# Landing semaphores of the small parameter tables: the loads on the SP queue and the PE waits ahead of the parameter transposes

A Trainium2 kernel in raw Bass, reviewed for correctness before it was run.

## The reference

~~~python
import math
import jax
import jax.numpy as jnp
from jax import lax
import numpy as np
D_MODEL = 1024
BATCH = 1
SEQ = 256
DEPTH = 2
MEM_LEN = 256
HEAD_DIM = 128
A_HEADS = 8
B_HEADS = 8
A_WIDTH = A_HEADS * HEAD_DIM
B_WIDTH = B_HEADS * HEAD_DIM
EVEN_WIDTH = A_WIDTH + B_WIDTH
EVEN_IN = 3 * A_WIDTH + 3 * B_WIDTH + EVEN_WIDTH
C_WIDTH = D_MODEL
C_BLOCKS = 8
C_BLOCK_DIM = C_WIDTH // C_BLOCKS
CONV_WIDTH = 4
RG_C = 8.0
D_HEADS = 8
D_WIDTH = D_HEADS * HEAD_DIM
ODD_WIDTH = C_WIDTH + D_WIDTH
ODD_IN = C_WIDTH + 3 * D_WIDTH + ODD_WIDTH
HGRN_CHUNK = 32
RET_CHUNK = 64
MOBA_BLOCK = 256
MOBA_TOPK = 3
MOBA_QCHUNK = 16
ROPE_THETA = 500000.0
ROPE_DIM = HEAD_DIM // 4
RET_THETA = 10000.0
XA_HEADS = 4
XA_HEAD_DIM = 128
XA_WIDTH = XA_HEADS * XA_HEAD_DIM
N_EVEN = (DEPTH + 1) // 2
N_ODD = DEPTH // 2
EPS = 1e-6
kernel_name = 'hybrid_hgrn2_moba_rglru_retention'
def rms_norm(x, gain):
    xf = x.astype(jnp.float32)
    y = xf * lax.rsqrt(jnp.mean(xf * xf, axis=-1, keepdims=True) + EPS)
    return (y * gain.astype(jnp.float32)).astype(x.dtype)
def head_rms_norm(o, gain):
    H, d = o.shape[-2:]
    y = o * lax.rsqrt(jnp.mean(o * o, axis=-1, keepdims=True) + EPS)
    return y * gain.astype(jnp.float32).reshape(H, d)
def head_group_norm(o, gain, bias):
    H, d = o.shape[-2:]
    mu = jnp.mean(o, axis=-1, keepdims=True)
    var = jnp.mean(jnp.square(o - mu), axis=-1, keepdims=True)
    y = (o - mu) * lax.rsqrt(var + EPS)
    return y * gain.astype(jnp.float32).reshape(H, d) + bias.astype(jnp.float32).reshape(H, d)
def rotary(x, pos, rot_dim, theta):
    half = rot_dim // 2
    inv = theta ** (-jnp.arange(half, dtype=jnp.float32) / half)
    ang = pos.astype(jnp.float32)[..., None] * inv
    cos = jnp.cos(ang)[:, :, None, :]
    sin = jnp.sin(ang)[:, :, None, :]
    xf = x.astype(jnp.float32)
    x1, x2, rest = xf[..., :half], xf[..., half:rot_dim], xf[..., rot_dim:]
    out = jnp.concatenate([x1 * cos - x2 * sin, x2 * cos + x1 * sin, rest], axis=-1)
    return out.astype(x.dtype)
def chunk_state_scan(decay, u):
    def step(s, inp):
        dec, uc = inp
        return dec * s + uc, s
    s0 = jnp.zeros(u.shape[:2] + u.shape[3:], u.dtype)
    _, s_prev = lax.scan(step, s0, (jnp.moveaxis(decay, 2, 0), jnp.moveaxis(u, 2, 0)))
    return jnp.moveaxis(s_prev, 0, 2)
def hgrn2_chunked(q, f_logit, i, lb):
    B, S, H, d = q.shape
    n = S // HGRN_CHUNK
    def to_chunks(t):
        return t.astype(jnp.float32).reshape(B, n, HGRN_CHUNK, H, d).transpose(0, 3, 1, 2, 4)
    lbb = lb.astype(jnp.float32)[None, :, None, None, :]
    f = lbb + (1.0 - lbb) * jax.nn.sigmoid(to_chunks(f_logit))
    k = 1.0 - f
    qc, vc = to_chunks(q), to_chunks(i)
    b = jnp.cumsum(jnp.log(f), axis=3)
    b_last = b[:, :, :, -1:, :]
    q_dec = qc * jnp.exp(b)
    k_inv = k * jnp.exp(-b)
    k_end = k * jnp.exp(b_last - b)
    causal = jnp.tril(jnp.ones((HGRN_CHUNK, HGRN_CHUNK), bool))
    att = jnp.where(causal, jnp.einsum('bhncd,bhnsd->bhncs', q_dec, k_inv), 0.0)
    o_intra = jnp.einsum('bhncs,bhnsv->bhncv', att, vc)
    u = jnp.einsum('bhnsd,bhnsv->bhndv', k_end, vc)
    decay = jnp.exp(b_last[:, :, :, 0, :])[..., None]
    s_prev = chunk_state_scan(decay, u)
    o_inter = jnp.einsum('bhncd,bhndv->bhncv', q_dec, s_prev)
    return (o_intra + o_inter).transpose(0, 2, 3, 1, 4).reshape(B, S, H, d)
def moba_attention(q, k, v):
    B, S, H, d = q.shape
    nb = -(-S // MOBA_BLOCK)
    s_pad = nb * MOBA_BLOCK
    n_sel = min(MOBA_TOPK, nb - 1)
    n_chunks = s_pad // MOBA_QCHUNK
    scale = d ** -0.5
    def to_bhsd(t):
        t = t.astype(jnp.float32).transpose(0, 2, 1, 3)
        return jnp.pad(t, ((0, 0), (0, 0), (0, s_pad - S), (0, 0)))
    q, k, v = to_bhsd(q), to_bhsd(k), to_bhsd(v)
    k_blocks = k.reshape(B, H, nb, MOBA_BLOCK, d)
    v_blocks = v.reshape(B, H, nb, MOBA_BLOCK, d)
    if n_sel > 0:
        k_mean = jnp.mean(k_blocks, axis=3)
        gate = jnp.einsum('bhsd,bhnd->bhsn', q, k_mean)
        q_block = jnp.arange(s_pad) // MOBA_BLOCK
        fully_past = jnp.arange(nb)[None, :] < q_block[:, None]
        gate = jnp.where(fully_past, gate, -jnp.inf)
        top_val, top_idx = lax.top_k(gate, n_sel)
        sel_valid = jnp.isfinite(top_val)
    else:
        top_idx = jnp.zeros((B, H, s_pad, 0), jnp.int32)
        sel_valid = jnp.zeros((B, H, s_pad, 0), bool)
    def per_chunk(t):
        return jnp.moveaxis(t.reshape(B, H, n_chunks, MOBA_QCHUNK, *t.shape[3:]), 2, 0)
    b_ix = jnp.arange(B)[:, None, None, None]
    h_ix = jnp.arange(H)[None, :, None, None]
    n_gather = n_sel * MOBA_BLOCK
    def attend(args):
        c, qc, idx, valid = args
        start = c * MOBA_QCHUNK
        own = start // MOBA_BLOCK
        k_own = lax.dynamic_slice_in_dim(k, own * MOBA_BLOCK, MOBA_BLOCK, axis=2)
        v_own = lax.dynamic_slice_in_dim(v, own * MOBA_BLOCK, MOBA_BLOCK, axis=2)
        q_pos = start + jnp.arange(MOBA_QCHUNK)
        k_pos = own * MOBA_BLOCK + jnp.arange(MOBA_BLOCK)
        s_own = jnp.einsum('bhqd,bhjd->bhqj', qc, k_own) * scale
        s_own = jnp.where(k_pos[None, :] <= q_pos[:, None], s_own, -jnp.inf)
        k_sel = k_blocks[b_ix, h_ix, idx]
        v_sel = v_blocks[b_ix, h_ix, idx]
        s_sel = jnp.einsum('bhqd,bhqnjd->bhqnj', qc, k_sel) * scale
        s_sel = jnp.where(valid[..., None], s_sel, -jnp.inf)
        p = jax.nn.softmax(jnp.concatenate([s_sel.reshape(B, H, MOBA_QCHUNK, n_gather), s_own], axis=-1), axis=-1)
        p_sel = p[..., :n_gather].reshape(B, H, MOBA_QCHUNK, n_sel, MOBA_BLOCK)
        p_own = p[..., n_gather:]
        return jnp.einsum('bhqnj,bhqnjd->bhqd', p_sel, v_sel) + jnp.einsum('bhqj,bhjd->bhqd', p_own, v_own)
    out = lax.map(attend, (jnp.arange(n_chunks), per_chunk(q), per_chunk(top_idx), per_chunk(sel_valid)))
    out = jnp.moveaxis(out, 0, 2).reshape(B, H, s_pad, d)[:, :, :S]
    return out.transpose(0, 2, 1, 3)
def rglru_branch(cx, conv_w, conv_b, wa, ba, wx, bx, lam):
    B, S, C = cx.shape
    xc = lax.conv_general_dilated(cx, conv_w[:, None, :], window_strides=(1,),
                                  padding=[(CONV_WIDTH - 1, 0)],
                                  dimension_numbers=('NWC', 'WIO', 'NWC'),
                                  feature_group_count=C)
    xf = xc.astype(jnp.float32) + conv_b.astype(jnp.float32)
    xb = xf.reshape(B, S, C_BLOCKS, C_BLOCK_DIM)
    r = jax.nn.sigmoid(jnp.einsum('bshi,hij->bshj', xb, wa.astype(jnp.float32)).reshape(B, S, C) + ba.astype(jnp.float32))
    ig = jax.nn.sigmoid(jnp.einsum('bshi,hij->bshj', xb, wx.astype(jnp.float32)).reshape(B, S, C) + bx.astype(jnp.float32))
    log_a = -RG_C * r * jax.nn.softplus(-lam.astype(jnp.float32))
    a = jnp.exp(log_a)
    u = jnp.sqrt(-jnp.expm1(2.0 * log_a)) * ig * xf
    def combine(left, right):
        a1, b1 = left
        a2, b2 = right
        return a1 * a2, a2 * b1 + b2
    _, h = lax.associative_scan(combine, (a, u), axis=1)
    return h
def retention_chunked(q, k, v, pos):
    B, S, H, d = q.shape
    n = S // RET_CHUNK
    q = rotary(q, pos, d, RET_THETA)
    k = rotary(k, pos, d, RET_THETA)
    def to_chunks(t):
        return t.astype(jnp.float32).reshape(B, n, RET_CHUNK, H, d).transpose(0, 3, 1, 2, 4)
    qc, kc, vc = to_chunks(q), to_chunks(k) * (d ** -0.5), to_chunks(v)
    log_g = jnp.log(1.0 - 2.0 ** (-5.0 - jnp.arange(H, dtype=jnp.float32)))
    idx = jnp.arange(RET_CHUNK, dtype=jnp.float32)
    diff = idx[:, None] - idx[None, :]
    dmask = jnp.where(diff >= 0, jnp.exp(jnp.maximum(diff, 0.0) * log_g[:, None, None]), 0.0)
    att = jnp.einsum('bhncd,bhnsd->bhncs', qc, kc) * dmask[None, :, None]
    o_intra = jnp.einsum('bhncs,bhnsv->bhncv', att, vc)
    q_dec = qc * jnp.exp((idx + 1.0)[None, :] * log_g[:, None])[None, :, None, :, None]
    k_end = kc * jnp.exp((RET_CHUNK - 1.0 - idx)[None, :] * log_g[:, None])[None, :, None, :, None]
    u = jnp.einsum('bhnsd,bhnsv->bhndv', k_end, vc)
    chunk_decay = jnp.broadcast_to(jnp.exp(RET_CHUNK * log_g)[None, :, None, None, None], (1, H, n, 1, 1))
    s_prev = chunk_state_scan(chunk_decay, u)
    o_inter = jnp.einsum('bhncd,bhndv->bhncv', q_dec, s_prev)
    return (o_intra + o_inter).transpose(0, 2, 3, 1, 4).reshape(B, S, H, d)
def even_mixer(xn, pos, lb, w_in, hgrn_gain, w_out):
    B, S, _ = xn.shape
    h = jnp.einsum('bsd,de->bse', xn, w_in)
    splits = np.cumsum([A_WIDTH] * 3 + [B_WIDTH] * 3).tolist()
    aq, af, ai, bq, bk, bv, z = jnp.split(h, splits, axis=-1)
    def heads(t):
        return t.reshape(B, S, -1, HEAD_DIM)
    oa = hgrn2_chunked(heads(aq), heads(af), heads(ai), lb.reshape(A_HEADS, HEAD_DIM))
    oa = head_rms_norm(oa, hgrn_gain)
    ob = moba_attention(rotary(heads(bq), pos, ROPE_DIM, ROPE_THETA),
                        rotary(heads(bk), pos, ROPE_DIM, ROPE_THETA), heads(bv))
    y = jnp.concatenate([oa.reshape(B, S, A_WIDTH), ob.reshape(B, S, B_WIDTH)], axis=-1).astype(xn.dtype)
    y = y * jax.nn.silu(z)
    return jnp.einsum('bse,ed->bsd', y, w_out)
def odd_mixer(xn, pos, w_in, conv_w, conv_b, wa, ba, wx, bx, lam, ret_gain, ret_bias, w_out):
    B, S, _ = xn.shape
    h = jnp.einsum('bsd,de->bse', xn, w_in)
    splits = np.cumsum([C_WIDTH] + [D_WIDTH] * 3).tolist()
    cx, dq, dk, dv, z = jnp.split(h, splits, axis=-1)
    oc = rglru_branch(cx, conv_w, conv_b, wa, ba, wx, bx, lam)
    def heads(t):
        return t.reshape(B, S, D_HEADS, HEAD_DIM)
    od = head_group_norm(retention_chunked(heads(dq), heads(dk), heads(dv), pos), ret_gain, ret_bias)
    y = jnp.concatenate([oc, od.reshape(B, S, D_WIDTH)], axis=-1).astype(xn.dtype)
    y = y * jax.nn.silu(z)
    return jnp.einsum('bse,ed->bsd', y, w_out)
def memory_cross_attention(xn, mem, mem_gain, wq, wkv, wo):
    B, S, _ = xn.shape
    M = mem.shape[1]
    mn = rms_norm(mem, mem_gain)
    q = jnp.einsum('bsd,de->bse', xn, wq).reshape(B, S, XA_HEADS, XA_HEAD_DIM)
    kv = jnp.einsum('bmd,de->bme', mn, wkv)
    k, v = jnp.split(kv, 2, axis=-1)
    k = k.reshape(B, M, XA_HEADS, XA_HEAD_DIM)
    v = v.reshape(B, M, XA_HEADS, XA_HEAD_DIM)
    s = jnp.einsum('bqhd,bkhd->bhqk', q.astype(jnp.float32), k.astype(jnp.float32)) * (XA_HEAD_DIM ** -0.5)
    p = jax.nn.softmax(s, axis=-1)
    o = jnp.einsum('bhqk,bkhd->bqhd', p, v.astype(jnp.float32)).reshape(B, S, XA_WIDTH).astype(xn.dtype)
    return jnp.einsum('bse,ed->bsd', o, wo)
def setup_inputs(seed: int = 0) -> dict:
    key = jax.random.key(seed)
    ks = jax.random.split(key, 26)
    def w(k, shape, fan_in, scale=1.0):
        return jax.random.normal(k, shape, jnp.float32) * (scale * fan_in ** -0.5)
    def gain(k, shape):
        return 1.0 + 0.02 * jax.random.normal(k, shape, jnp.float32)
    def small(k, shape):
        return 0.02 * jax.random.normal(k, shape, jnp.float32)
    x = jax.random.normal(ks[0], (BATCH, SEQ, D_MODEL), jnp.float32)
    mem = jax.random.normal(ks[1], (BATCH, MEM_LEN, D_MODEL), jnp.float32)
    offsets = jax.random.randint(ks[2], (BATCH, 1), 0, 4096, dtype=jnp.int32)
    positions = (jnp.arange(SEQ, dtype=jnp.int32)[None, :] + offsets).astype(jnp.int32)
    u = jax.random.uniform(ks[16], (N_ODD, C_WIDTH), jnp.float32, minval=0.9, maxval=0.999)
    a0 = u ** (1.0 / RG_C)
    lam = jnp.log(a0) - jnp.log1p(-a0)
    return {
        'x': x,
        'mem': mem,
        'positions': positions,
        'hgrn_lb_logits': 0.5 * jax.random.normal(ks[3], (DEPTH + 1, A_WIDTH), jnp.float32),
        'ev_norm': gain(ks[4], (N_EVEN, D_MODEL)),
        'ev_w_in': w(ks[5], (N_EVEN, D_MODEL, EVEN_IN), D_MODEL),
        'ev_hgrn_gain': gain(ks[6], (N_EVEN, A_WIDTH)),
        'ev_w_out': w(ks[7], (N_EVEN, EVEN_WIDTH, D_MODEL), EVEN_WIDTH),
        'od_norm': gain(ks[8], (N_ODD, D_MODEL)),
        'od_w_in': w(ks[9], (N_ODD, D_MODEL, ODD_IN), D_MODEL),
        'od_conv_w': w(ks[10], (N_ODD, CONV_WIDTH, C_WIDTH), CONV_WIDTH),
        'od_conv_b': small(ks[11], (N_ODD, C_WIDTH)),
        'od_rg_wa': w(ks[12], (N_ODD, C_BLOCKS, C_BLOCK_DIM, C_BLOCK_DIM), C_BLOCK_DIM),
        'od_rg_ba': small(ks[13], (N_ODD, C_WIDTH)),
        'od_rg_wx': w(ks[14], (N_ODD, C_BLOCKS, C_BLOCK_DIM, C_BLOCK_DIM), C_BLOCK_DIM),
        'od_rg_bx': small(ks[15], (N_ODD, C_WIDTH)),
        'od_rg_lambda': lam,
        'od_ret_gain': gain(ks[17], (N_ODD, D_WIDTH)),
        'od_ret_bias': small(ks[18], (N_ODD, D_WIDTH)),
        'od_w_out': w(ks[19], (N_ODD, ODD_WIDTH, D_MODEL), ODD_WIDTH),
        'xa_norm': gain(ks[20], (DEPTH, D_MODEL)),
        'xa_mem_norm': gain(ks[21], (DEPTH, D_MODEL)),
        'xa_wq': w(ks[22], (DEPTH, D_MODEL, XA_WIDTH), D_MODEL),
        'xa_wkv': w(ks[23], (DEPTH, D_MODEL, 2 * XA_WIDTH), D_MODEL),
        'xa_wo': w(ks[24], (DEPTH, XA_WIDTH, D_MODEL), XA_WIDTH),
        'final_norm': gain(ks[25], (D_MODEL,)),
    }
def reference(x, mem, positions, hgrn_lb_logits, ev_norm, ev_w_in, ev_hgrn_gain, ev_w_out,
              od_norm, od_w_in, od_conv_w, od_conv_b, od_rg_wa, od_rg_ba, od_rg_wx, od_rg_bx,
              od_rg_lambda, od_ret_gain, od_ret_bias, od_w_out,
              xa_norm, xa_mem_norm, xa_wq, xa_wkv, xa_wo, final_norm):
    lb_all = jnp.cumsum(jax.nn.softmax(hgrn_lb_logits.astype(jnp.float32), axis=0), axis=0)
    for layer in range(DEPTH):
        if layer % 2 == 0:
            e = layer // 2
            x = x + even_mixer(rms_norm(x, ev_norm[e]), positions, lb_all[layer],
                               ev_w_in[e], ev_hgrn_gain[e], ev_w_out[e])
        else:
            o = layer // 2
            x = x + odd_mixer(rms_norm(x, od_norm[o]), positions, od_w_in[o], od_conv_w[o], od_conv_b[o],
                              od_rg_wa[o], od_rg_ba[o], od_rg_wx[o], od_rg_bx[o], od_rg_lambda[o],
                              od_ret_gain[o], od_ret_bias[o], od_w_out[o])
        x = x + memory_cross_attention(rms_norm(x, xa_norm[layer]), mem, xa_mem_norm[layer],
                                       xa_wq[layer], xa_wkv[layer], xa_wo[layer])
    return rms_norm(x, final_norm)
_drawn_inputs = setup_inputs
def setup_inputs(seed=0):
    import zlib
    import numpy as np
    out = dict(_drawn_inputs(seed))
    spreads = {}
    factors = {'ev_hgrn_gain': 5.115,
     'od_norm': 3.588,
     'od_rg_ba': 22.831,
     'od_rg_bx': 8.0,
     'od_ret_gain': 8.0,
     'od_ret_bias': 8.0,
     'xa_norm': 8.0,
     'xa_mem_norm': 8.0,
     'final_norm': 7.824}
    for name, (base, spread) in spreads.items():
        noise = np.random.default_rng([zlib.crc32(name.encode()), seed]).standard_normal(out[name].shape)
        drawn = base * np.exp(spread * noise) if base else spread * noise
        out[name] = jnp.asarray(drawn.astype(out[name].dtype))
    for name, factor in factors.items():
        out[name] = (out[name] * factor).astype(out[name].dtype)
    return out
~~~

## The kernel before

This version failed with a semaphore race:

~~~text
SemaphoreRace: PE (I-2596) waits for semaphore $118 prm_landed >= 32, which can be met by SP (I-57) (incremented it to 16), SP (I-58) (incremented it to 32) and also by SP (I-68) (incremented it to 176), SP (I-69) (incremented it to 192): on hardware the wait may pass after either.
~~~

Parts that the change does not touch are left out, as marked.

~~~python
from contextlib import ExitStack
import numpy as np
import concourse.bass as bass
from concourse import mybir
F32 = mybir.dt.float32
F32R = mybir.dt.float32r
I32 = mybir.dt.int32
ALU = mybir.AluOpType
ACT = mybir.ActivationFunctionType
AX_X = mybir.AxisListType.X
P = 128
S = 256
D = 1024
KC = D // P
T = S // P
HG = 4
EPS = 1e-6
HGRN_CHUNK = 32
NCH = S // HGRN_CHUNK
RG_C = 8.0
SCALE = float(P) ** -0.5
NEG = -1e30
FAR = 1e6
ROUND = 1.5 * 2.0 ** 23
TWO_PI_A = 6.28125
TWO_PI_B = float(np.float32(round((2 * np.pi - TWO_PI_A) * 2.0 ** 20) / 2.0 ** 20))
TWO_PI_C = float(2 * np.pi - TWO_PI_A - TWO_PI_B)
PI_IN = 3.1415925
PARAM_ROWS = [("ev_norm", 8), ("hgrn_lb_logits", 24), ("od_rg_lambda", 8), ("ev_hgrn_gain", 8), ("od_norm", 8),
              ("od_conv_w", 32), ("od_conv_b", 8), ("od_rg_ba", 8), ("od_rg_bx", 8), ("od_ret_gain", 8),
              ("od_ret_bias", 8), ("xa_norm", 16), ("xa_mem_norm", 16)]
N_EARLY = 40
PARAM_AT, N_ROWS = {}, 0
for _name, _rows in PARAM_ROWS:
    PARAM_AT[_name] = N_ROWS
    N_ROWS += _rows
C_INV_RET, C_INV_MOBA, C_SIGN_RET, C_SIGN_MOBA, C_LOG_G, N_CONST = 0, 1, 2, 3, 4, 12
SLABS = []
for _g in range(2):
    SLABS += [("A", "f", "F", _g), ("A", "i", "T", _g), ("A", "q", "F", _g), ("A", "z", "F", _g)]
for _g in range(2):
    SLABS += [("B", "q", "F", _g), ("B", "k", "F", _g), ("B", "v", "T", _g), ("B", "z", "F", _g)]
SLABS += [("OUT0", (0, 0), "T", 0), ("OUT0", (0, 1), "T", 0), ("OUT0", (1, 0), "T", 0), ("OUT0", (1, 1), "T", 0)]
SLABS += [("XA0", "k", "F", 0), ("XA0", "q", "F", 0), ("XA0", "v", "T", 0), ("XA0", "o", "W", 0), ("XA1", "k", "F", 0)]
for _g in range(2):
    SLABS += [("C", "x", "F", _g), ("C", "z", "F", _g)]
for _g in range(2):
    SLABS += [("D", "q", "F", _g), ("D", "k", "F", _g), ("D", "v", "T", _g), ("D", "z", "F", _g)]
SLABS += [("OUT1", (0, 0), "T", 0), ("OUT1", (0, 1), "T", 0), ("OUT1", (1, 0), "T", 0), ("OUT1", (1, 1), "T", 0)]
SLABS += [("XA1", "v", "T", 0), ("XA1", "q", "F", 0), ("XA1", "o", "W", 0)]
NSLAB = len(SLABS)
def slab(stage, part, g=0):
    return [n for n, s in enumerate(SLABS) if s[0] == stage and s[1] == part and s[3] == g][0]
TURN = {}
_t = 0
for _n, (_stage, _part, _kind, _g) in enumerate(SLABS):
    if _stage[:3] == "OUT" and _part[0] == 1:
        TURN[_n] = TURN[_n - 2]
    else:
        TURN[_n] = _t
        _t += 2 if _kind == "W" or (_stage[:2] == "XA" and _part == "q") else 1
ROW_SLABS = [n for n, (_stage, _part, _kind, _g) in enumerate(SLABS)
             if _kind == "T" and not (_stage[:3] == "OUT" and _part[0] == 0)]
def hybrid_trunk(nc, I, out):
    with ExitStack() as ctx:
        def sb(name, shape, dt=F32):
            return ctx.enter_context(nc.sbuf_tensor(name, shape, dt))
        def sem(name):
            return ctx.enter_context(nc.semaphore(name))
        raw = sb("raw_weights", [P, 2, 4096])
        w_hi = sb("w_hi", [P, 4, 1024], F32R)
        w_lo = sb("w_lo", [P, 4, 1024], F32R)
        xT_hi = sb("xT_hi", [P, KC, S], F32R)
        xT_lo = sb("xT_lo", [P, KC, S], F32R)
        y_hi = sb("y_hi", [P, 2 * KC, S], F32R)
        y_lo = sb("y_lo", [P, 2 * KC, S], F32R)
        x_sb = sb("x_residual", [P, T, D])
        memT = sb("memT", [P, KC, S])
        W = sb("work", [P, 6, 1024])
        v_sb = sb("v_rows", [P, T, 512])
        zs = sb("z_silu", [P, 4, S])
        att = sb("att", [P, 4, 3 * P])
        junk = sb("junk", [P, 1024])
        shared = sb("shared_rows", [P, 2048])
        prm_rows = sb("prm_rows", [P, 2, P])
        prm = sb("prm", [P, N_ROWS])
        const = sb("const", [P, N_CONST])
        ident = sb("ident", [P, P])
        avg = sb("avg", [P, P], F32R)
        v_sum = sb("v_sum", [P, T, 4, 1])
        causal = sb("causal", [P, 3 * P])
        seen_f = sb("seen_f", [P, 3 * P])
        seen = sb("seen", [P, 3 * P], I32)
        chunk_sum = sb("chunk_sum", [P, 4, NCH, 1])
        chunk_decay = sb("chunk_decay", [P, 4, NCH, 1])
        half_decay = sb("half_decay", [P, 4, 4, 1])
        scan_mask = sb("scan_mask", [P, 1024])
        dist = sb("dist", [P, 3 * P])
        dmask = sb("dmask", [P, 4, 3 * P])
        trig = sb("trig", [P, 4, S])
        lbp = sb("lbp", [P, 6, KC])
        soft = sb("soft", [P, 8, KC])
        st = sb("stats", [P, 64])
        def wview(i, n=1):
            return W[:, i:i + n, :].rearrange("p a b -> p (a b)")
        mem_rows = shared[:, :].rearrange("p (t d) -> p t d", t=T)
        rg_w = shared[:, :].rearrange("p (m h c) -> p m h c", m=4, h=4)
        late_row = shared[:, 0:1024]
        packed = dmask[:, :, :].rearrange("p h c -> p (h c)")[:, 0:4 * S].rearrange("p (w t) -> p w t", w=4)
        rope_tmp = junk[:, :].rearrange("p (h t) -> p h t", h=4)
        fgain = wview(1)
        diag = W[:, 5, 0:P]
        square_hi = y_hi[:, 12:16, :].rearrange("p k t -> p (k t)")
        square_lo = y_lo[:, 12:16, :].rearrange("p k t -> p (k t)")
        kx = scan_mask[:, :].rearrange("p (h t) -> p h t", h=4)
        proj = [ctx.enter_context(nc.psum_tensor(f"proj{i}", [P, 512], F32)) for i in range(4)]
        head = [ctx.enter_context(nc.psum_tensor(f"head{i}", [P, 512], F32)) for i in range(4)]
        first_landed = [sem(f"first_landed{q}") for q in range(3)]
        w_landed = [sem(f"w_landed{i}") for i in range(2)]
        hi_ready = sem("hi_ready")
        lo_ready = sem("lo_ready")
        quarter_used = sem("quarter_used")
        first_tile_filled = sem("first_tile_filled")
        bank_free = [sem(f"bank_free{i}") for i in range(4)]
        x_landed = [sem(f"x_landed{t}") for t in range(T)]
        a_squared = sem("a_squared")
        mem_landed = sem("mem_landed")
        gain_landed = sem("gain_landed")
        prm_landed = sem("prm_landed")
        pos_landed = sem("pos_landed")
        rg_landed = [sem(f"rg_landed{g}") for g in range(2)]
        fgain_landed = sem("fgain_landed")
        out_landed = sem("out_landed")
        masks_filled = sem("masks_filled")
        masks_ready = sem("masks_ready")
        prm_turned = sem("prm_turned")
        prm_ready = sem("prm_ready")
        lb_max = sem("lb_max")
        lb_exp = sem("lb_exp")
        soft_abs = sem("soft_abs")
        soft_exp = sem("soft_exp")
        soft_ready = sem("soft_ready")
        angles_ready = sem("angles_ready")
        trig_ready = sem("trig_ready")
        first_lo = sem("first_lo")
        eps_filled = sem("eps_filled")
        half_ms = sem("half_ms")
        row_root = sem("row_root")
        diag_ready = sem("diag_ready")
        first_hi = sem("first_hi")
        row_normed = sem("row_normed")
        sumsq = sem("sumsq")
        inv_ready = sem("inv_ready")
        rstd_ready = sem("rstd_ready")
        normed = sem("normed")
        turned = sem("turned")
        memT_ready = sem("memT_ready")
        xT_hi_ready = sem("xT_hi_ready")
        xT_lo_ready = sem("xT_lo_ready")
        mn_hi_ready = sem("mn_hi_ready")
        mn_lo_ready = sem("mn_lo_ready")
        x_added = sem("x_added")
        last_filled = sem("last_filled")
        z_ready = sem("z_ready")
        v_ready = sem("v_ready")
        y_ready = sem("y_ready")
        y_hi_ready = sem("y_hi_ready")
        y_lo_ready = sem("y_lo_ready")
        conv_hi_ready = sem("conv_hi_ready")
        f_sig = sem("f_sig")
        f_ready = sem("f_ready")
        lnf_ready = sem("lnf_ready")
        b_ready = sem("b_ready")
        exps_ready = sem("exps_ready")
        half_decay_ready = sem("half_decay_ready")
        qdec_ready = sem("qdec_ready")
        kinv_ready = sem("kinv_ready")
        k_carried = sem("k_carried")
        q_carried = sem("q_carried")
        att_psum = sem("att_psum")
        att_ready = sem("att_ready")
        o_psum = sem("o_psum")
        o_square = sem("o_square")
        square_split = sem("square_split")
        ms_psum = sem("ms_psum")
        o_rstd = sem("o_rstd")
        q_rows = sem("q_rows_copied")
        k_rows = sem("k_rows_copied")
        q_ready = sem("q_ready")
        k_ready = sem("k_ready")
        scores = sem("scores")
        row_max = sem("row_max")
        probs = sem("probs")
        probs_norm = sem("probs_norm")
        probs_turned = sem("probs_turned")
        probsT_ready = sem("probsT_ready")
        cx_ready = sem("cx_ready")
        xf_ready = sem("xf_ready")
        gates_psum = sem("gates_psum")
        rgate_ready = sem("rgate_ready")
        igate_ready = sem("igate_ready")
        decay_ready = sem("decay_ready")
        one_minus = sem("one_minus")
        root_ready = sem("root_ready")
        root_used = sem("root_used")
        h_ready = sem("h_ready")
        dmask_ready = sem("dmask_ready")
        halves_swapped = sem("halves_swapped")
        early_ms = sem("early_ms")
        last_sumsq = sem("last_sumsq")
        last_root = sem("last_root")
        last_rstd = sem("last_rstd")
        fin_ready = sem("fin_ready")
        fin_act = sem("fin_act")
        first_gained = sem("first_gained")
        def blocks(i):
            return W[:, i, :].rearrange("p (h t) -> p h t", h=4)
        def pairs(i):
            return W[:, i, :].rearrange("p (h r c) -> p h r c", h=4, r=4)
        def param(name, k):
            c = PARAM_AT[name] + k
            return prm[:, c:c + 1]
        def dram_slab(n):
            stage, part, kind, g = SLABS[n]
            if stage in ("A", "B"):
                col = {"A": "qfi", "B": "qkv"}[stage].find(part) * D + 3 * D * (stage == "B")
                if part == "z":
                    col = 6 * D + D * (stage == "B")
                return I["ev_w_in"][0][:, col + 512 * g:col + 512 * g + 512].rearrange("(k p) n -> p k n", p=P)
            if stage in ("C", "D"):
                col = {"x": 0, "q": D, "k": 2 * D, "v": 3 * D, "z": 4 * D + D * (stage == "D")}[part]
                return I["od_w_in"][0][:, col + 512 * g:col + 512 * g + 512].rearrange("(k p) n -> p k n", p=P)
            if stage in ("OUT0", "OUT1"):
                w = I["ev_w_out" if stage == "OUT0" else "od_w_out"][0]
                kh, c = part
                return w[D * kh:D * kh + D, 512 * c:512 * c + 512].rearrange("(k p) n -> p k n", p=P)
            layer = int(stage[2])
            if part == "q":
                return I["xa_wq"][layer].rearrange("(k p) n -> p k n", p=P)
            if part in "kv":
                c = 512 * (part == "v")
                return I["xa_wkv"][layer][:, c:c + 512].rearrange("(k p) n -> p k n", p=P)
            return I["xa_wo"][layer].rearrange("(k p) n -> p k n", p=P)
        def raw_quarter(n, q):
            kind = SLABS[n][2]
            r = raw[:, n % 2, :]
            if kind == "F":
                return r.rearrange("p (k c) -> p k c", k=KC)[:, :, P * q:P * q + P]
            if kind == "T":
                return r.rearrange("p (k c) -> p k c", k=KC)[:, 2 * q:2 * q + 2, :]
            pair, half = (q // 2, q % 2) if n == NSLAB - 1 else (q % 2, q // 2)
            return r.rearrange("p (k c) -> p k c", k=4)[:, 2 * pair:2 * pair + 2, 512 * half:512 * half + 512]
        def ring_quarter(ring, n, q):
            return ring[:, q, :].rearrange("p (k c) -> p k c", k=KC if SLABS[n][2] == "F" else 2)
        def bank(n, u, half=0):
            return proj[2 * ((TURN[n] + half) % 2) + u]
        def free_of(n, u, half=0):
            return bank_free[2 * ((TURN[n] + half) % 2) + u]
        def filled(eng, n, u, half=0):
            kind = SLABS[n][2]
            if kind == "T" and u == 0:
                eng.wait_ge(first_tile_filled, ROW_SLABS.index(n) + 1)
                return
            eng.wait_ge(quarter_used, 4 * n + (2 * u + 2 if kind == "F" else 2 * half + 2 if kind == "W" else 4))
        def y_src(i):
            if i == 5:
                return late_row.rearrange("p (h t) -> p h t", h=4)
            return blocks((4, 4, 3, 3, 2, None, 2, 2)[i])
        def param_rows(eng, name, rows, landed):
            src = I[name]
            src = (src.rearrange("(k p) -> k p", p=P) if len(src.shape) == 1 else
                   src.rearrange("a (k p) -> (a k) p", p=P) if len(src.shape) == 2 else
                   src.rearrange("a b (k p) -> (a b k) p", p=P))
            r = PARAM_AT[name]
            t = r // P
            eng.dma_start(prm_rows[r - P * t:r - P * t + rows, t, :], src).then_inc(landed, 16)
        def turned_at(k):
            return head[k % 4][:, S * (k // 4):S * (k // 4) + S]
        def conv_out(g):
            if g:
                return v_sb[:, :, :].rearrange("p t c -> p (t c)").rearrange("p (h t) -> p h t", h=4)
            return blocks(2)
        block = ctx.enter_context(nc.Block())
        @block.sync
        def _(sp):
            for t in range(T):
                sp.dma_start(x_sb[:, t, :], I["x"][0][P * t:P * t + P, :]).then_inc(x_landed[t], 16)
            def first_quarter(q):
                sp.dma_start(raw_quarter(0, q), dram_slab(0)[:, :, P * q:P * q + P]).then_inc(first_landed[q], 16)
            first_quarter(0)
            first_quarter(1)
            sp.dma_start(raw[:, 0, :].rearrange("p (k c) -> p k c", k=KC)[:, :, 2 * P:4 * P],
                         dram_slab(0)[:, :, 2 * P:4 * P]).then_inc(first_landed[2], 16)
            for name, rows in PARAM_ROWS[1:3]:
                param_rows(sp, name, rows, prm_landed)
            for n in range(1, NSLAB):
                if n == 2:
                    for name, rows in PARAM_ROWS[3:]:
                        param_rows(sp, name, rows, prm_landed)
                    sp.dma_start(const[:], I["shape_constants"]).then_inc(pos_landed, 16)
                    sp.dma_start(memT[:, 0, :].bitcast(I32), I["positions"].broadcast_to([P, S])).then_inc(pos_landed, 16)
                if n >= 2:
                    sp.wait_ge(lo_ready, 4 * (n - 1))
                if n == slab("B", "z", 0):
                    sp.dma_start(mem_rows, I["mem"][0].rearrange("(t p) d -> p t d", p=P)).then_inc(mem_landed, 16)
                if n == slab("C", "x", 0):
                    for m, name in enumerate(("od_rg_wa", "od_rg_wx")):
                        for g in range(2):
                            sp.dma_start(rg_w[:, 2 * g + m], I[name][0][4 * g:4 * g + 4].rearrange(
                                "h i j -> i h j")).then_inc(rg_landed[g], 16)
                sp.dma_start(raw[:, n % 2, :].rearrange("p (k c) -> p k c", k=4 if SLABS[n][2] == "W" else KC),
                             dram_slab(n)).then_inc(w_landed[n % 2], 16)
            sp.wait_ge(turned, 4 * 5)
            sp.dma_start(fgain, I["final_norm"].rearrange("(a d) -> a d", a=1).broadcast_to([P, D])
                         ).then_inc(fgain_landed, 16)
            sp.wait_ge(fin_ready, 1)
            sp.dma_start(out[0][0:P, 512:1024], x_sb[:, 0, 512:1024]).then_inc(out_landed, 16)
            sp.wait_ge(fin_ready, 2)
            sp.dma_start(out[0][0:P, 0:512], x_sb[:, 0, 0:512]).then_inc(out_landed, 16)
            sp.wait_ge(fin_ready, 3)
            sp.dma_start(out[0][P:S, 512:1024], x_sb[:, 1, 512:1024]).then_inc(out_landed, 16)
            sp.wait_ge(out_landed, 16 * 4)
        @block.gpsimd
        def _(pool):
            pool.memset(ident[:], 0.0)
            pool.drain()
            pool.affine_select(out=ident[:], in_=ident[:], compare_op=ALU.not_equal, fill=1.0, base=0,
                               pattern=[[-1, P]], channel_multiplier=1)
            pool.drain().then_inc(masks_ready, 1)
            pool.wait_ge(first_hi, 2)
            pool.tensor_tensor(ring_quarter(w_lo, 0, 0), raw_quarter(0, 0), ring_quarter(w_hi, 0, 0).bitcast(F32),
                               ALU.subtract).then_inc(first_lo, 1)
            pool.wait_ge(masks_filled, 1)
            for c in (0, 2 * P):
                pool.affine_select(out=seen_f[:, c:c + P], in_=seen_f[:, c:c + P], compare_op=ALU.is_ge, fill=0.0,
                                   base=0, pattern=[[1, P]], channel_multiplier=-1)
            pool.drain()
            pool.tensor_copy(seen[:], seen_f[:]).then_inc(masks_ready, 1)
            pool.iota(dist[:, 0:S], pattern=[[1, S]], base=0, channel_multiplier=-1,
                      allow_small_or_imprecise_dtypes=True)
            pool.iota(dist[:, S:3 * P], pattern=[[1, P]], base=0, channel_multiplier=-1,
                      allow_small_or_imprecise_dtypes=True)
            pool.drain()
            for c in (0, 2 * P):
                pool.affine_select(out=causal[:, c:c + P], in_=causal[:, c:c + P], compare_op=ALU.is_ge, fill=NEG,
                                   base=0, pattern=[[-1, P]], channel_multiplier=1)
            pool.affine_select(out=dist[:, 0:S], in_=dist[:, 0:S], compare_op=ALU.is_ge, fill=FAR, base=0,
                               pattern=[[1, S]], channel_multiplier=-1)
            pool.affine_select(out=dist[:, S:3 * P], in_=dist[:, S:3 * P], compare_op=ALU.is_ge, fill=FAR, base=0,
                               pattern=[[1, P]], channel_multiplier=-1)
            pool.memset(zs[:, 0, 0:P], 1.0 / P)
            pool.drain()
            pool.tensor_copy(avg[:], zs[:, 0, 0:P])
            pool.memset(att[:], 0.0)
            pool.drain().then_inc(masks_ready, 1)
            def y_low(i):
                G = i % 4
                pool.wait_ge(y_hi_ready, i + 1 + (i >= 4))
                pool.tensor_tensor(y_lo[:, 4 * G:4 * G + 4, :], y_src(i), y_hi[:, 4 * G:4 * G + 4, :].bitcast(F32),
                                   ALU.subtract).then_inc(y_lo_ready, 1)
            def keys_carried(g):
                pool.wait_ge(exps_ready, 3 * g + 3)
                f = chunk_decay
                pool.tensor_tensor(half_decay[:, :, 0:4:3, :], f[:, :, 2:5:2, :], f[:, :, 3:6:2, :], ALU.mult)
                pool.tensor_copy(half_decay[:, :, 1:3, :], f[:, :, 3:5, :])
                pool.drain()
                pool.tensor_tensor(half_decay[:, :, 0:4:3, :], half_decay[:, :, 0:4:3, :], f[:, :, 1:7:5, :],
                                   ALU.mult)
                pool.drain().then_inc(half_decay_ready, 1)
                pool.wait_ge(kinv_ready, g + 1)
                pool.tensor_tensor(pairs(1)[:, :, 0:4:2, :], pairs(0)[:, :, 0:4:2, :],
                                   f[:, :, 1:8:4, :].broadcast_to([P, 4, 2, 64]), ALU.mult)
                pool.tensor_tensor(pairs(2)[:, :, 0:2, :], pairs(0)[:, :, 0:2, :],
                                   half_decay[:, :, 0:2, :].broadcast_to([P, 4, 2, 64]), ALU.mult
                                   ).then_inc(k_carried, 1)
            def gated_input(g):
                pool.wait_ge(igate_ready, g + 1)
                pool.tensor_tensor(blocks(4), blocks(4), conv_out(g), ALU.mult)
            def decay_square(g):
                pool.wait_ge(decay_ready, g + 1)
                pool.drain()
                pool.tensor_tensor(conv_out(g), blocks(5), blocks(5), ALU.mult).then_inc(a_squared, 1)
            def conv_high():
                pool.wait_ge(y_ready, 5)
                pool.tensor_copy(y_hi[:, 0:4, :], y_src(4)).then_inc(conv_hi_ready, 1)
            keys_carried(0)
            y_low(0)
            keys_carried(1)
            for i in range(1, 4):
                y_low(i)
# ... lines 391 to 406 left out
        def _(act):
# ... lines 408 to 458 left out
            def y_high(i):
                G = i % 4
# ... lines 461 to 785 left out
            def stage_c(g):
                cx, z = slab("C", "x", g), slab("C", "z", g)
                cxp = wview(0, 2)[:, 0:4 * (S + 3)].rearrange("p (h t) -> p h t", h=4)
                def rows(u):
                    filled(act, cx, u)
                    if g:
# ... lines 792 to 805 left out
                ahead(cx, 2)
                rows(0)
                ahead(cx, 3)
                rows(1)
                if g:
                    tanhs(0)
# ... lines 812 to 1514 left out
        def _(pe):
# ... lines 1516 to 1554 left out
                        pe.matmul(dst, x_hi[:, k0 + k, tok], wh[:, k, :], start=first and k == 0, stop=False)
                        pe.matmul(dst, x_lo[:, k0 + k, tok], wh[:, k, :], start=False, stop=False)
                        last = pe.matmul(dst, x_hi[:, k0 + k, tok], wl[:, k, :], start=False, stop=final and k == 1)
                    if t == 0 and final and SLABS[n][2] == "T":
                        last.then_inc(first_tile_filled, 1)
                last.then_inc(quarter_used, 1)
            def last_products(q, t):
                n, pair, half = NSLAB - 1, q // 2, q % 2
                if pair == 0:
                    take_bank(n, t, half)
                split_ready(n, q)
                wh, wl = ring_quarter(w_hi, n, q), ring_quarter(w_lo, n, q)
                tok = slice(P * t, P * t + P)
                def columns(dst, cols):
                    for k in range(2):
                        kc = KC + 2 * pair + k
                        pe.matmul(dst, y_hi[:, kc, tok], wh[:, k, cols], start=(pair == 0 and k == 0), stop=False)
                        pe.matmul(dst, y_lo[:, kc, tok], wh[:, k, cols], start=False, stop=False)
                        done = pe.matmul(dst, y_hi[:, kc, tok], wl[:, k, cols], start=False, stop=(pair == 1 and k == 1))
                    if pair:
                        done.then_inc(last_filled, 1)
                if t and half:
                    columns(bank(n, t, half)[:, 0:256], slice(0, 256))
                    columns(head[2][:, 0:256], slice(256, 512))
                else:
                    columns(bank(n, t, half)[:], slice(0, 512))
            def slab_f(n, qs=range(4), x=(xT_hi, xT_lo), norm=None):
                for q in qs:
                    quarter_f(n, q, x[0], x[1], norm=norm if q == 0 else None)
            def slab_t(n, qs=range(4), x=(xT_hi, xT_lo), k0=0, start=True, stop=True):
                for q in qs:
                    quarter_t(n, q, x[0], x[1], k0 + 2 * q, start=start, stop=stop)
            def turn_rows(src, norm):
                pe.wait_ge(normed, 2 * norm)
                for b in range(4):
                    for k in (b, b + 4):
                        for t in range(T):
                            last = pe.transpose(turned_at(k)[:, P * t:P * t + P], src[:, t, P * k:P * k + P], ident[:])
                    last.then_inc(turned, 1)
            def warm_up(n):
                for _ in range(n):
                    pe.matmul(proj[3][:, 0:P], ident[:], ident[:], start=True, stop=True)
            pe.wait_ge(masks_ready, 1)
            warm_up(6)
            pe.wait_ge(gain_landed, 16)
            pe.transpose(proj[2][:, 0:KC], prm_rows[0:KC, 0, :], ident[0:KC, 0:KC]).then_inc(prm_turned, 1)
            warm_up(2)
            def first_tile_turned(b):
                for k in (b, b + 4):
                    pe.matmul(turned_at(k)[:, 0:P], x_sb[:, 0, P * k:P * k + P], diag, start=True, stop=True)
            def second_tile_turned(b):
                pe.wait_ge(row_normed, b // 2 + 1)
                for k in (b, b + 4):
                    last = pe.transpose(turned_at(k)[:, P:S], mem_rows[:, 1, P * k:P * k + P], ident[:])
                last.then_inc(turned, 1)
            pe.wait_ge(diag_ready, 1)
            for b in range(3):
                first_tile_turned(b)
            second_tile_turned(0)
            second_tile_turned(1)
            first_tile_turned(3)
            second_tile_turned(2)
            second_tile_turned(3)
            def first_quarter_products(n):
                take_bank(n, 0)
                pe.wait_ge(first_hi, 2)
                dst = bank(n, 0)[:, 0:S]
                wh, wl = ring_quarter(w_hi, n, 0), ring_quarter(w_lo, n, 0)
                def low(ks):
                    pe.wait_ge(first_lo, 1)
                    for k in ks:
                        last = pe.matmul(dst, wl[:, k, :], xT_hi[:, k, :], start=False, stop=(k == KC - 1))
                    return last
                for k in range(KC):
                    pe.wait_ge(xT_lo_ready, k + 1)
                    pe.matmul(dst, wh[:, k, :], xT_hi[:, k, :], start=(k == 0), stop=False)
                    pe.matmul(dst, wh[:, k, :], xT_lo[:, k, :], start=False, stop=False)
                    if 4 <= k < KC - 1:
                        low([k - 4])
                low(range(3, KC)).then_inc(quarter_used, 1)
            def second_quarter_products(n):
                pe.wait_ge(hi_ready, 2)
                dst = bank(n, 0)[:, S:2 * S]
                wh, wl = ring_quarter(w_hi, n, 1), ring_quarter(w_lo, n, 1)
                for k in range(KC):
                    pe.matmul(dst, wh[:, k, :], xT_hi[:, k, :], start=(k == 0), stop=False)
                    pe.matmul(dst, wh[:, k, :], xT_lo[:, k, :], start=False, stop=False)
                pe.wait_ge(lo_ready, 2)
                for k in range(KC):
                    last = pe.matmul(dst, wl[:, k, :], xT_hi[:, k, :], start=False, stop=(k == KC - 1))
                last.then_inc(quarter_used, 1)
            def first_slab(n):
                first_quarter_products(n)
                second_quarter_products(n)
                pe.wait_ge(prm_ready, 1)
                pe.wait_ge(prm_landed, 16 * 2)
                pe.transpose(proj[2][:, 0:N_EARLY], prm_rows[0:N_EARLY, 0, :], ident[0:N_EARLY, 0:N_EARLY]
                             ).then_inc(prm_turned, 1)
                slab_f(n, [2, 3])
                pe.wait_ge(prm_ready, 2)
            def late_params():
                pe.wait_ge(prm_landed, 16 * (len(PARAM_ROWS) - 1))
                pe.transpose(head[0][:, 0:P], prm_rows[:, 0, :], ident[:])
                pe.transpose(head[0][:, P:N_ROWS], prm_rows[0:N_ROWS - P, 1, :], ident[0:N_ROWS - P, 0:N_ROWS - P]
                             ).then_inc(prm_turned, 1)
            def out_a(g):
                for h in range(4):
                    pe.wait_ge(att_ready, 4 * g + h + 1)
                    last = values_out(h, [(0, 0, S, att[:, h, 0:S]), (1, P, P, att[:, h, S:3 * P])])
                    if h % 2:
                        last.then_inc(o_psum, 1)
            def mean_square(u):
                pe.matmul(head[2 + u][:], avg[:], square_hi[:, 512 * u:512 * u + 512], start=True, stop=False)
                pe.matmul(head[2 + u][:], avg[:], square_lo[:, 512 * u:512 * u + 512], start=False, stop=True
                          ).then_inc(ms_psum, 1)
            def mean_square_a(g):
                for u in range(2):
                    pe.wait_ge(square_split, 2 * g + u + 1)
                    mean_square(u)
            def stage_a(g):
                f, q, i, z = (slab("A", c, g) for c in "fqiz")
                if g:
                    slab_f(f, [0])
                    mean_square_a(0)
                    slab_f(f, [1, 2, 3])
                    slab_t(i)
                    slab_f(q)
                else:
                    first_slab(f)
                    slab_t(i)
                    late_params()
                    slab_f(q)
                slab_f(z, [0])
                pe.wait_ge(kinv_ready, g + 1)
                pe.wait_ge(qdec_ready, 2 * g + 2)
                if g:
                    pe.wait_ge(y_ready, g)
                else:
                    pe.wait_ge(prm_ready, 3)
                for h in range(4):
                    for t in range(T):
                        c = S * h + P * t
                        pe.matmul(head[h][:, S * t:S * t + P], W[:, 0, c:c + P], W[:, 4, c:c + P],
                                  start=True, stop=True)
                slab_f(z, [1])
                pe.wait_ge(k_carried, g + 1)
                pe.wait_ge(q_carried, g + 1)
                for h in range(4):
                    for t in range(T):
                        pe.matmul(head[h][0:64, S * t + 64:S * t + P], pairs(1)[:, h, 2 * t, :],
                                  pairs(1)[:, h, 2 * t + 1, :], start=True, stop=True)
                for h in range(4):
                    c = S * h
                    pe.matmul(head[h][:, P:S], W[:, 2, c:c + P], W[:, 2, c + P:c + S], start=True, stop=True
                              ).then_inc(att_psum, 1)
                slab_f(z, [2, 3])
                pe.wait_ge(v_ready, 2 * g + 2)
                pe.wait_ge(att_ready, 4 * g + 4)
                out_a(g)
            def values_out(h, spans):
                dst = head[h // 2][:, S * (h % 2):S * (h % 2) + S]
                for j, (t, a, w, src) in enumerate(spans):
                    last = pe.matmul(dst[:, a:a + w], v_sb[:, t, P * h:P * h + P], src, start=(j == 0),
                                     stop=(j == len(spans) - 1), skip_group_check=True)
                return last
            def turn_probs_b(g):
                for h in range(4):
                    pe.wait_ge(probs_norm, 4 * g + h + 1)
                    for c in range(3):
                        last = pe.transpose(head[h][:, P * c:P * c + P],
                                            wview(2, 2)[:, 384 * h + P * c:384 * h + P * c + P], ident[:])
                    last.then_inc(probs_turned, 1)
            def out_b(g):
                pe.wait_ge(v_ready, 4 + 2 * g + 2)
                pe.wait_ge(probsT_ready, 4 * g + 4)
                for h in range(4):
                    pt = wview(4, 2)[:, 384 * h:384 * h + 384]
                    last = values_out(h, [(0, 0, S, pt[:, 0:S]), (1, P, P, pt[:, S:3 * P])])
                    if h % 2:
                        last.then_inc(o_psum, 1)
            def stage_b(g):
                q, k, v, z = (slab("B", c, g) for c in "qkvz")
                if g == 0:
                    slab_f(q, [0])
                    mean_square_a(1)
                    slab_f(q, [1, 2, 3])
                    slab_f(k)
                    slab_t(v)
                else:
                    slab_f(q, [0, 1])
                    turn_probs_b(0)
                    slab_f(q, [2])
                    out_b(0)
                    slab_f(q, [3])
                    slab_f(k)
                    slab_t(v, [0, 1])
                    pe.wait_ge(y_ready, 3)
# ... lines 1752 to 1942 left out
_INS = ['x', 'mem', 'positions', 'hgrn_lb_logits', 'ev_norm', 'ev_w_in', 'ev_hgrn_gain', 'ev_w_out', 'od_norm',
        'od_w_in', 'od_conv_w', 'od_conv_b', 'od_rg_wa', 'od_rg_ba', 'od_rg_wx', 'od_rg_bx', 'od_rg_lambda',
        'od_ret_gain', 'od_ret_bias', 'od_w_out', 'xa_norm', 'xa_mem_norm', 'xa_wq', 'xa_wkv', 'xa_wo', 'final_norm']
def kernel(**inputs):
# ... lines 1947 to 1954 left out
    for name, a in given.items():
        arrays[f"in_{name}_dram"] = a
        aps[name] = nc.dram_tensor(f"in_{name}_dram", a.shape, _mybir.dt.from_np(a.dtype), kind="ExternalInput").ap()
    out = nc.dram_tensor("out_0_dram", (1, S, D), F32, kind="ExternalOutput").ap()
# ... lines 1959 to 1962 left out
~~~

## The change

The parameter rows loaded on the SP queue reach `prm_rows` in two batches: two tables needed early, for the HGRN lower bound and the RG-LRU lambda, and ten needed later. The change gives the early batch its own semaphore, `early_prm_landed`, so that PE can transpose the first 40 rows without the late loads counting towards its wait. The late batch keeps `prm_landed`, and its wait is lowered to the number of loads that still increment it.

~~~diff
--- before.py
+++ after.py
@@ -125,8 +125,9 @@
         x_landed = [sem(f"x_landed{t}") for t in range(T)]
         a_squared = sem("a_squared")
         mem_landed = sem("mem_landed")
         gain_landed = sem("gain_landed")
+        early_prm_landed = sem("early_prm_landed")
         prm_landed = sem("prm_landed")
         pos_landed = sem("pos_landed")
         rg_landed = [sem(f"rg_landed{g}") for g in range(2)]
         fgain_landed = sem("fgain_landed")
@@ -291,9 +292,9 @@
             first_quarter(1)
             sp.dma_start(raw[:, 0, :].rearrange("p (k c) -> p k c", k=KC)[:, :, 2 * P:4 * P],
                          dram_slab(0)[:, :, 2 * P:4 * P]).then_inc(first_landed[2], 16)
             for name, rows in PARAM_ROWS[1:3]:
-                param_rows(sp, name, rows, prm_landed)
+                param_rows(sp, name, rows, early_prm_landed)
             for n in range(1, NSLAB):
                 if n == 2:
                     for name, rows in PARAM_ROWS[3:]:
                         param_rows(sp, name, rows, prm_landed)
@@ -1646,15 +1647,15 @@
             def first_slab(n):
                 first_quarter_products(n)
                 second_quarter_products(n)
                 pe.wait_ge(prm_ready, 1)
-                pe.wait_ge(prm_landed, 16 * 2)
+                pe.wait_ge(early_prm_landed, 16 * 2)
                 pe.transpose(proj[2][:, 0:N_EARLY], prm_rows[0:N_EARLY, 0, :], ident[0:N_EARLY, 0:N_EARLY]
                              ).then_inc(prm_turned, 1)
                 slab_f(n, [2, 3])
                 pe.wait_ge(prm_ready, 2)
             def late_params():
-                pe.wait_ge(prm_landed, 16 * (len(PARAM_ROWS) - 1))
+                pe.wait_ge(prm_landed, 16 * (len(PARAM_ROWS) - 3))
                 pe.transpose(head[0][:, 0:P], prm_rows[:, 0, :], ident[:])
                 pe.transpose(head[0][:, P:N_ROWS], prm_rows[0:N_ROWS - P, 1, :], ident[0:N_ROWS - P, 0:N_ROWS - P]
                              ).then_inc(prm_turned, 1)
             def out_a(g):
~~~

## The check

The check is the build for the chip, then a run in the instruction-level simulator with its race detector on. The run must end, and the outputs must be finite and agree with the reference within bounds. The ways it can end:

A. it passes
B. a data race: two accesses to the same memory (SBUF, PSUM or DRAM) that nothing orders, a PSUM bank conflict among them
C. a semaphore race: a wait that different increments can meet, or an increment or clear that is not ordered with a wait and can change what the wait sees
D. deadlock or hang: instructions wait on each other for ever, whether the build finds the cycle, the simulator stops, or the run times out
E. NaN or inf turns up in an output or on the way
F. wrong values: finite, but they differ from the reference by more than the check allows
G. a read of memory that was never written or still holds another tile's data, or an access out of bounds
H. the build refuses the kernel: no space, an operand or instruction that the hardware rules do not allow, or a check of the builder such as low-precision accumulation
I. the chip stops the program with an error

## The review, before the run

**The reported fault.** Previously twelve DMAs incremented `prm_landed`, two early and ten late. PE waited for 32 with nothing between that wait and the issue of the late ten. A DMA's 16 increments come from engines that finish independently (the Trainium skill, "DMA: Bandwidth & Descriptors"), so 32 did not name the first two loads. The race was real.

**Early count.** `PARAM_ROWS[1:3]` is `hgrn_lb_logits` and `od_rg_lambda`, so two DMAs give 32. `pe.wait_ge(early_prm_landed, 16 * 2)` waits for the whole total. In the code shown nothing else increments the new semaphore, so only both landings together can meet the wait.

**Late count.** `PARAM_ROWS` has 13 entries, and `PARAM_ROWS[3:]` is ten of them, giving 160. `16 * (len(PARAM_ROWS) - 3)` is 160. The old 192 would have hung; the new value is reachable and is again the full total. The issue under `if n == 2:` precedes `sp.wait_ge(lo_ready, 4 * (n - 1))`, so these loads depend on no later PE work and form no cycle.

**Rows covered.** `ev_norm` takes rows 0–7, `hgrn_lb_logits` 8–31 and `od_rg_lambda` 32–39. `N_EARLY = 40` therefore matches `gain_landed` plus the early pair. PE waits on `gain_landed` before its first transpose, so rows 0–7 are ordered as well.

The late rows run from 40 to 159. `od_ret_bias` ends at 127, `xa_norm` starts at 128, and no table straddles the two slots of `prm_rows`. The late transpose reads 128 rows of slot 0 and `N_ROWS - P` = 32 rows of slot 1. PE has by then passed all three landing waits, so no row is unwritten or still in flight.

**Concurrent writes.** Late DMAs may land during the early transpose. They write rows 40 and up, or slot 1, while that transpose reads `prm_rows[0:N_EARLY, 0, :]`. The partitions are disjoint, so this is no data race.

**PSUM.** The early transpose writes `proj[2]` after `prm_ready` 1. Slab 0 has `TURN` 0 and uses `proj[0]` and `proj[1]`. `pe.wait_ge(prm_ready, 2)` stands before slab 1 takes `proj[2]`. The late transpose writes `head[0]`, whose earlier contents are the turned x tiles; `first_quarter_products` has already waited for `xT_lo_ready` up to 8. `prm_ready` 3 is awaited before the attention matmuls reuse that bank. None of this changes.

**Semaphore budget.** `prm_landed` was `$118`, and 18 are created before it, which suggests a base of 100. The list grows from 106 to 107, ending near 206 of 256. The new allocation fits.

**Other shared DMA semaphores.**
- `rg_landed[g]` receives two loads each.
- `pos_landed` receives two loads in the code shown.
- `out_landed` is awaited at 64; three of its four stores are in view.
- `w_landed[n % 2]` is throttled by `lo_ready`: slab n is not issued until slab n-2 has been split. This is sound provided the hidden wait on it precedes that split.

**Shapes and numerics.** No operand, layout or arithmetic changes.

**Least trusted place.** The opening of slab 0 deserves the least trust. Pool subtracts quarter 0 from `raw` and signals only `first_lo`, while SP refills `raw[:, 0]` after `lo_ready` 4. The code that must tie `first_lo` to `lo_ready` is left out.

A hidden waiter on `prm_landed` with an old count would also hang or race; the visible consumers go through `prm_turned` and `prm_ready`. The earlier failure arose in the first slab, so it may have hidden a later, independent fault. That is the main remaining risk.

Chances: A 0.74, B 0.08, C 0.06, D 0.03, E 0.01, F 0.05, G 0.01, H 0.01, I 0.01.

Forecast: A.

## The result

The version passed the check. It also gave the right result on a Trainium2 chip.

## Why

**The early wait now has one way to be met.** In the failing version the wait for 32 was open to I-57 and I-58, which had brought the semaphore to 16 and 32, and also to I-68 and I-69, which brought it to 176 and 192. SP issues two early loads, then slab 1, then ten late loads. No SP wait stands among them, because `sp.wait_ge(lo_ready, 4 * (n - 1))` comes after the late loads at `n == 2`.

A DMA's increments come from up to sixteen engines that finish independently, and on the SP queue the sequencer posts at once the increments of the engines that the DMA does not use (the Trainium skill, "DMA: Bandwidth & Descriptors"). Increments of a late load could therefore fill a count of 32 while an early load was still landing. With `param_rows(sp, name, rows, early_prm_landed)` in the loop over `PARAM_ROWS[1:3]`, exactly two DMAs raise the new semaphore. `pe.wait_ge(early_prm_landed, 16 * 2)` asks for all of it.

**The late wait is again the full total.** `PARAM_ROWS` has 13 entries and `PARAM_ROWS[3:]` has ten, so `prm_landed` ends at 160. The new count `16 * (len(PARAM_ROWS) - 3)` is 160. Leaving the old `- 1` would have asked for 192, which nothing could reach, and PE would have hung in `late_params` (not run). A smaller count would have let a subset of the ten loads satisfy it, which is the reported fault again (not run).

**The data behind each wait is complete.** Rows 0–7 are `ev_norm`, awaited through `gain_landed`. Rows 8–31 and 32–39 are the early pair, which gives `N_EARLY = 40`. Rows 40–159 are the late ten. PE runs `first_slab` before `late_params`, so at the late transpose it has passed all three waits. The late wait no longer counts the early loads, but PE's program order still covers them.

**Late writes beside the early transpose touch other bytes.** The transpose reads `prm_rows[0:N_EARLY, 0, :]`. Late loads into slot 0 write partitions 40–127. Those into slot 1 write partitions 0–31, but in the other half of the free dimension. Had `N_EARLY` exceeded 40, the transpose would have read rows whose loads it had not awaited (not run).

**No cycle is added.** The early loads wait for nothing on SP. The late loads are issued before SP's first wait. Each of the two changed PE waits depends only on DMAs already free to run.

**The semaphore fits.** The tool names `prm_landed` as `$118`, and 18 semaphores are created before it. The visible list grows from 106 to 107, against 256 per core.

**What the evidence settles.** The two versions differ only in these four places, and the first failed on this wait while the second passed. That ties the pass to the split for the reported fault. The parts of the kernel left unprinted are covered only by the whole run passing. In particular, the order between `first_lo`, `lo_ready` and the refill of `raw[:, 0]` cannot be read from the printed code.

## On a chip

A simulator pass leaves open in which order the engines of several DMAs finish on the device; the skill page on DMA says they finish independently, so for the two parameter waits safety rests on each asking for its semaphore's full total, which the code shows. The chip run gave the right result, which agrees with this but shows only the timing of that run.

## The review in hindsight

The forecast was right. The deciding step was counting both semaphores to their ends: two loads against `16 * 2`, and ten loads against `16 * (len(PARAM_ROWS) - 3)`, with the remark that each wait asks for the full total. It also checked that the late transpose may drop the early loads from its count, since PE has already waited for them.

There is one small flaw. On the late writes during the early transpose the review says "The partitions are disjoint". For slot 1 this is false: those rows land on partitions 0–31, which the transpose also reads. The accesses are safe because slot 1 is a different stretch of each partition, as the index `t` in `prm_rows[r - P * t:r - P * t + rows, t, :]` shows. The conclusion stands.

Its caution about the start of slab 0 and about a later fault hidden behind the first was reasonable given the lines left out; the run showed no such fault.

## What to carry to other kernels

When several DMAs in flight share a semaphore, and the later ones are issued without waiting for the earlier ones to land, a wait below the total of everything that may already be issued does not name particular transfers. Give each batch that is awaited separately its own semaphore, and make the wait equal to that batch's full total. After such a split, recount every other wait on the old semaphore, and check that a reader relying on both batches is still behind both waits.
